# A change to a kernel

A Trainium2 kernel in raw Bass. Each change is traced through the code before it is run; then its result is given, and at the end why.

## The inputs

From the reference program:

~~~python
D_MODEL = 1024
BATCH = 1
SEQ = 1024
DEPTH = 1
GLA_HEADS = 4
GLA_DK = 64
GLA_DV = 128
GLA_GATE_RANK = 16
GLA_GATE_TAU = 16.0
GLA_CHUNK = 64
DIFF_HEADS = 4
DIFF_DK = 64
DIFF_DV = 2 * DIFF_DK
ROPE_DIM = DIFF_DK // 4
ROPE_THETA = 500000.0
Q_BLOCK = 128
MIX_WIDTH = GLA_HEADS * GLA_DV + DIFF_HEADS * DIFF_DV
IN_SPLITS = [
    GLA_HEADS * GLA_DK,
    GLA_HEADS * GLA_DK,
    GLA_HEADS * GLA_DV,
    GLA_GATE_RANK,
    GLA_HEADS * GLA_DV,
    2 * DIFF_HEADS * DIFF_DK,
    2 * DIFF_HEADS * DIFF_DK,
    DIFF_HEADS * DIFF_DV,
]
IN_WIDTH = int(sum(IN_SPLITS))
SPLIT_IDX = [int(v) for v in np.cumsum(IN_SPLITS)[:-1]]
PEER_HEADS = 8
PEER_NKEYS = 128
PEER_EXPERTS = PEER_NKEYS * PEER_NKEYS
PEER_QDIM = 256
PEER_TOPK = 16
PEER_TOKEN_BLOCK = 128
RMS_EPS = 1e-6
kernel_name = "hymba_gla_diffattn_peer_block"
_drawn_inputs = setup_inputs
def setup_inputs(seed: int = 0) -> dict:
    key = jax.random.key(seed)
    ks = jax.random.split(key, 24)
    f32 = jnp.float32
    L, D = DEPTH, D_MODEL
    nrm = lambda k, shape, sc: jax.random.normal(k, shape, f32) * sc
    x = jax.random.normal(ks[0], (BATCH, SEQ, D), f32)
    offsets = jax.random.randint(ks[1], (BATCH, 1), 0, 4096, dtype=jnp.int32)
    positions = (jnp.arange(SEQ, dtype=jnp.int32)[None, :] + offsets).astype(jnp.int32)
    return {
        "x": x,
        "positions": positions,
        "g_mix": 1.0 + nrm(ks[2], (L, D), 0.1),
        "w_in": nrm(ks[3], (L, D, IN_WIDTH), D ** -0.5),
        "w_gla_gate": nrm(ks[4], (L, GLA_GATE_RANK, GLA_HEADS * GLA_DK), GLA_GATE_RANK ** -0.5),
        "b_gla_gate": nrm(ks[5], (L, GLA_HEADS * GLA_DK), 0.1),
        "g_gla_out": 1.0 + nrm(ks[6], (L, GLA_DV), 0.1),
        "g_q": 1.0 + nrm(ks[7], (L, DIFF_DK), 0.1),
        "g_k": 1.0 + nrm(ks[8], (L, DIFF_DK), 0.1),
        "lambda_q1": nrm(ks[9], (L, DIFF_DK), 0.1),
        "lambda_k1": nrm(ks[10], (L, DIFF_DK), 0.1),
        "lambda_q2": nrm(ks[11], (L, DIFF_DK), 0.1),
        "lambda_k2": nrm(ks[12], (L, DIFF_DK), 0.1),
        "g_diff_sub": 1.0 + nrm(ks[13], (L, DIFF_DV), 0.1),
        "w_out": nrm(ks[14], (L, MIX_WIDTH, D), MIX_WIDTH ** -0.5),
        "g_ffn": 1.0 + nrm(ks[15], (L, D), 0.1),
        "w_peer_q": nrm(ks[16], (L, D, PEER_HEADS * PEER_QDIM), D ** -0.5),
        "peer_sub_keys": nrm(ks[17], (L, PEER_HEADS, 2, PEER_NKEYS, PEER_QDIM // 2), (PEER_QDIM // 2) ** -0.5),
        "peer_u": nrm(ks[18], (L, PEER_EXPERTS, D), D ** -0.5),
        "peer_v": nrm(ks[19], (L, PEER_EXPERTS, D), 0.5),
    }
def setup_inputs(seed=0):
    import zlib
    import numpy as np
    out = dict(_drawn_inputs(seed))
    spreads = {}
    factors = {'lambda_q1': 2.794, 'lambda_k1': 5.286}
    for name, (base, spread) in spreads.items():
        noise = np.random.default_rng([zlib.crc32(name.encode()), seed]).standard_normal(out[name].shape)
        drawn = base * np.exp(spread * noise) if base else spread * noise
        out[name] = __import__('jax').numpy.asarray(drawn.astype(out[name].dtype))
    for name, factor in factors.items():
        out[name] = (out[name] * factor).astype(out[name].dtype)
    return out
~~~

## The kernel

This version passes the check below. Parts that the changes do not touch are left out, as marked.

~~~python
import itertools
from contextlib import ExitStack
import numpy as np
import concourse.bass as bass
from concourse import mybir
F32 = mybir.dt.float32
F16 = mybir.dt.float16
BF16 = mybir.dt.bfloat16
I32 = mybir.dt.int32
U32 = mybir.dt.uint32
ALU = mybir.AluOpType
ACT = mybir.ActivationFunctionType
AX = mybir.AxisListType
P = 128
SEQ = 1024
D = 1024
KT = D // P
NT = SEQ // P
HALF = 512
GLA_H, GLA_DK, GLA_DV, GLA_RANK, GLA_TAU, CHUNK = 4, 64, 128, 16, 16.0, 64
# ... lines 21 to 26 left out
PEER_H, NKEYS, QDIM, TOPK = 8, 128, 256, 16
PICKS = PEER_H * TOPK
NS = 2
ND = NT - NS
DSEQ = ND * P
DHALF = DSEQ // 2
# ... lines 33 to 35 left out
BASE = 64
# ... lines 37 to 41 left out
    def step(self, ins):
        self.n += 1
        ins.then_inc(self.sem, 1)
# ... lines 45 to 49 left out
class Space:
# ... lines 51 to 54 left out
    def ps(self, name, shape, dt=F32):
        return self.ctx.enter_context(self.nc.psum_tensor(f"{self.tag}_{name}", shape, dt))
# ... lines 57 to 61 left out
class Constants:
    def __init__(self, nc, io, T, S):
        self.nc, self.io, self.T = nc, io, T
# ... lines 65 to 84 left out
        nc, io, T = self.nc, self.io, self.T
# ... lines 86 to 89 left out
        nc, io, T = self.nc, self.io, self.T
# ... lines 91 to 101 left out
        nc, T = self.nc, self.T
# ... lines 103 to 110 left out
        c.step(nc.gpsimd.affine_select(out=T.ident[:], in_=T.ident[:], compare_op=ALU.not_equal, fill=1.0,
                                       base=0, pattern=[[-1, P]], channel_multiplier=1))
        c.step(nc.gpsimd.affine_select(out=T.causal[:], in_=T.causal[:], compare_op=ALU.is_ge, fill=-1e30,
                                       base=0, pattern=[[-1, P]], channel_multiplier=1))
        c.step(nc.gpsimd.affine_select(out=T.tri[:], in_=T.tri[:], compare_op=ALU.is_ge, fill=0.0,
                                       base=0, pattern=[[1, P]], channel_multiplier=-1))
# ... lines 117 to 120 left out
        nc, T = self.nc, self.T
        dve.wait_ge(self.gain_loaded, 16)
        nc.vector.tensor_scalar(T.g_mix[:], T.g_mix[:], S_W, None, ALU.mult).then_inc(self.gain_ready, 1)
    def tables(self, dve):
        nc, T = self.nc, self.T
# ... lines 126 to 139 left out
        for part in (c1, c2, c3):
            c.link(nc.vector.scalar_tensor_tensor(flat, self.turns[:], -part, flat, ALU.mult, ALU.add))
# ... lines 142 to 152 left out
        nc, T = self.nc, self.T
# ... lines 154 to 158 left out
        nc, T = self.nc, self.T
# ... lines 160 to 163 left out
def split_mm(pe, out, a_hi, a_lo, b_hi, b_lo, first, last):
    pe.matmul(out, a_hi, b_hi, start=first, stop=False)
    pe.matmul(out, a_hi, b_lo, start=False, stop=False)
    return pe.matmul(out, a_lo, b_hi, start=False, stop=last)
COLS = [("qk", 0, 512), ("ga", 1024, GLA_RANK), ("gv", 512, 512), ("gr", 1040, 512), ("dq", 1552, 512),
        ("dk", 2064, 512), ("dv", 2576, 512)]
GA_T = SEQ // 4
# ... lines 171 to 181 left out
def project_in(nc, io, T):
    KVR = 4
    with ExitStack() as ctx:
        S = Space(nc, ctx, "a")
# ... lines 186 to 190 left out
        w_in = S.sb("w_in", [P, 2, 2, HALF])
        w_hi = S.sb("w_hi", [P, 2, KT, HALF], F16)
        w_lo = S.sb("w_lo", [P, 2, KT, HALF], F16)
        sq = S.sb("sq", [P, 2, HALF])
# ... lines 195 to 198 left out
        acc = [S.ps(f"acc{b}", [P, HALF]) for b in range(3)]
        spare = S.ps("spare", [P, HALF])
        turned = [S.ps(f"turned{b}", [P, KT, P]) for b in range(2)]
# ... lines 202 to 271 left out
        o_n = flat_cum[:, 0:2 * HALF].rearrange("p (b h v) -> p b h v", b=2, h=GLA_H)
        act_gla = gla_out(T)
        four = [gate[n // 2][:, n % 2 * HALF:(n % 2 + 1) * HALF] for n in range(4)]
# ... lines 275 to 330 left out
        def _(act):
# ... lines 332 to 389 left out
            for half in range(2):
                if half:
                    const.sines(act)
                for j in range(4):
                    r = 4 * half + j
                    act.wait_ge(acc_full, r + 1)
                    nc.scalar.activation(T.gqk[:, j, half * HALF:(half + 1) * HALF], acc[r % 3][:], ACT.Copy,
# ... lines 397 to 444 left out
        def _(dve):
# ... lines 446 to 459 left out
            def rope(x, c):
# ... lines 461 to 463 left out
                tmp = [x_in[:, 2 + n // 2, n % 2 * HALF:(n % 2 + 1) * HALF].rearrange(
# ... lines 465 to 520 left out
            def norms(t):
# ... lines 522 to 525 left out
                for h in range(GLA_H):
                    cols = slice(h * GLA_DV, (h + 1) * GLA_DV)
                    last = nc.vector.scalar_tensor_tensor(o_n[:, t % 2, h, :], o_s[:, t % 2, cols], oss[:, t, h:h + 1],
                                                          T.gr[:, t, cols], ALU.mult, ALU.mult)
# ... lines 530 to 537 left out
            for t in range(NT):
                dve.wait_ge(hi_done, t + 1)
                toks = slice(t * P, (t + 1) * P)
                nc.vector.scalar_tensor_tensor(T.act_lo[:, :, toks], turned[t % 2][:], S_ACT, T.act_hi[:, :, toks],
# ... lines 542 to 611 left out
        def _(pe):
# ... lines 613 to 640 left out
            def scores(t):
# ... lines 642 to 646 left out
                for h in range(GLA_H):
                    r = slice((h % 2) * GLA_DK, (h % 2 + 1) * GLA_DK)
                    toks = slice(t * P, (t + 1) * P)
                    last = pe.matmul(att[h % 2][:, h // 2, :], T.gqk[r, 2 + h // 2, toks], T.gqk[r, h // 2, toks],
                                     start=True, stop=True)
                last.then_inc(att_done, 1)
            def outputs(t):
                pe.wait_ge(masked, t + 1)
                if t:
                    pe.wait_ge(o_free, t)
                for h in range(GLA_H):
                    r = slice((h % 2) * GLA_DK, (h % 2 + 1) * GLA_DK)
                    last = pe.matmul(o[h % 2][:, h // 2, :], att_m[:, t % 2, h, :], T.gv[:, t, h * GLA_DV:(h + 1) * GLA_DV],
                                     start=True, stop=False)
                    for c in range(2):
                        toks = slice(t * P + c * CHUNK, t * P + (c + 1) * CHUNK)
                        last = pe.matmul(o[h % 2][c * CHUNK:(c + 1) * CHUNK, h // 2, :], T.gqk[r, h // 2, toks],
                                         state[r, 2 * t + c, h // 2, :], start=False, stop=True)
                last.then_inc(o_done, 1)
# ... lines 666 to 679 left out
            for half in range(2):
                if half:
                    pe.wait_ge(lo_done, NT)
                toks = slice(half * HALF, (half + 1) * HALF)
                for j in range(4):
# ... lines 685 to 687 left out
                    for k in range(KT):
                        last = split_mm(pe, acc[r % 3][:], w_hi[:, 0, k, j * P:(j + 1) * P],
                                        w_lo[:, 0, k, j * P:(j + 1) * P], T.act_hi[:, k, toks], T.act_lo[:, k, toks],
# ... lines 691 to 696 left out
            for r in range(4):
                n = first_result[1] + r
                pe.wait_ge(acc_free, BASE + n - 2)
                toks = slice(r * GA_T, (r + 1) * GA_T)
                for k in range(KT):
                    last = split_mm(pe, acc[n % 3][0:GLA_RANK, 0:GA_T], w_hi[:, 1, k, 0:GLA_RANK],
                                    w_lo[:, 1, k, 0:GLA_RANK], T.act_hi[:, k, toks], T.act_lo[:, k, toks],
                                    k == 0, k == KT - 1)
                last.then_inc(acc_full, 1)
            for c in range(2, len(COLS)):
                pe.wait_ge(w_lo_done, PIECES * (c + 1))
                for t in range(NT):
# ... lines 709 to 711 left out
                    toks = slice(t * P, (t + 1) * P)
                    for k in range(KT):
                        last = split_mm(pe, acc[n % 3][:], T.act_hi[:, k, toks], T.act_lo[:, k, toks],
# ... lines 715 to 724 left out
                    for n in tile_of(slot, OUTPUTS):
                        outputs(n)
                    for n in tile_of(slot, TURNS_O):
                        turn_output(n)
                if COLS[c][0] == "gv":
                    pe.wait_ge(acc_free, BASE + first_result[2])
                    for ct in range(2):
                        for half in range(2):
                            toks = slice(half * HALF, (half + 1) * HALF)
                            last = pe.matmul(gate[ct][:, toks], T.w_gate[:, ct * P:(ct + 1) * P], ga[:, toks],
# ... lines 735 to 739 left out
def tile_at(step, first):
    b, off = divmod(step - first, DIFF_H)
# ... lines 742 to 754 left out
def diff_attention(nc, io, T):
    SCALE = DIFF_DK ** -0.5
    with ExitStack() as ctx:
        S = Space(nc, ctx, "d")
# ... lines 759 to 771 left out
        ring = [S.ps(f"ring{b}", [P, SEQ]) for b in range(3)]
        a_ps = S.ps("a_ps", [P, HALF])
        o = S.ps("o", [P, DIFF_DV])
# ... lines 775 to 777 left out
        def qk_of(b, n):
            return ring[buffers["qk", b][0]][:, n * HALF:(n + 1) * HALF].rearrange("p (h t) -> p h t", h=DIFF_H)
        def turned_of(b):
            return ring[buffers["turn", b][0]][:, 0:HALF].rearrange("p (h t) -> p h t", h=DIFF_H)
# ... lines 782 to 828 left out
        def _(pe):
            pe.wait_ge(mask_ready, 2)
            def take(*what):
# ... lines 832 to 834 left out
                elif had and had[0] == "qk":
                    pe.wait_ge(qk_lo, 2 * had[1] + 2)
                elif had:
# ... lines 838 to 844 left out
            def scores(u, m):
# ... lines 846 to 852 left out
                for k0 in range(0, keys, HALF):
                    k1 = min(keys, k0 + HALF)
                    toks = slice(b * P, (b + 1) * P)
                    split_mm(pe, sc[:, k0:k1], q_hi[r, h, toks], q_lo[r, h, toks], k_hi[r, h, k0:k1],
# ... lines 857 to 948 left out
        def _(dve):
            c = Chain(dve, vec_step)
            def qk_low(b):
                toks = slice(b * P, (b + 1) * P)
                for n, (hi, lo) in enumerate(((q_hi, q_lo), (k_hi, k_lo))):
                    dve.wait_ge(qk_hi, 2 * b + n + 1)
                    nc.vector.scalar_tensor_tensor(lo[:, :, toks], qk_of(b, n), S_ACT, hi[:, :, toks], ALU.mult,
# ... lines 956 to 985 left out
            def turned_lo(b):
                dve.wait_ge(hi_done, b + 1)
                toks = slice(b * P, (b + 1) * P)
                nc.vector.scalar_tensor_tensor(T.act_lo[:, DIFF_H:2 * DIFF_H, toks], turned_of(b), T.g_sub[:, 0:1],
                                               T.act_hi[:, DIFF_H:2 * DIFF_H, toks], ALU.mult,
# ... lines 991 to 1006 left out
def project_out(nc, io, T):
    with ExitStack() as ctx:
        S = Space(nc, ctx, "o")
# ... lines 1010 to 1013 left out
        def normed_tile(t):
            return T.xs[:, t, :] if t < NS else xs[:, t % 2, :]
# ... lines 1016 to 1018 left out
        acc = [S.ps(f"acc{b}", [P, D]) for b in range(2)]
        turned = [S.ps(f"turned{b}", [P, KT, P]) for b in range(2)]
# ... lines 1021 to 1054 left out
        def _(pe):
            def project(t):
                if t >= 2:
                    pe.wait_ge(h_done, t - 1)
                toks = slice(t * P, (t + 1) * P)
                for k in range(KT):
                    if t == 0:
                        pe.wait_ge(w_lo_done, k + 1)
                    for half in range(2):
                        cols = slice(half * HALF, (half + 1) * HALF)
                        last = split_mm(pe, acc[t % 2][:, cols], T.act_hi[:, k, toks], T.act_lo[:, k, toks],
                                        w_hi[:, k, cols], w_lo[:, k, cols], k == 0, k == KT - 1)
# ... lines 1067 to 1095 left out
        def _(dve):
# ... lines 1097 to 1101 left out
            for t in range(NT + 1):
# ... lines 1103 to 1112 left out
                if t:
                    dve.wait_ge(hi_done, t)
                    toks = slice((t - 1) * P, t * P)
                    nc.vector.scalar_tensor_tensor(T.act_lo[:, :, toks], turned[(t - 1) % 2][:], S_ACT,
                                                   T.act_hi[:, :, toks], ALU.mult, ALU.subtract).then_inc(lo_done, 1)
S_U = 64.0
EARLY_R = 2
EARLY_S = 4
EARLY_RING = 2
ROWS = 5
SPREAD_JOBS = 0
BLOCK = 64
NBLOCK = DSEQ // BLOCK
# ... lines 1126 to 1128 left out
N_RETRIEVE = sum(HEAD_TILES)
N_EARLY = N_RETRIEVE + EARLY_S * NBLOCK
class EarlyTiles:
    def __init__(self, nc, io, T, S, ring, first, count):
        self.nc, self.T, self.ring = nc, T, ring
        rows = io.peer_u[0, first * P:(first + count) * P, :]
        self.u_rows = rows.rearrange("(c b p) d -> c b p d", b=ring, p=P)
        self.kept_rows = T.kept[first * P:(first + count) * P, :].rearrange("(c b p) t -> c b p t", b=ring, p=P)
# ... lines 1137 to 1141 left out
        self.u_ps = S.ps("u_ps", [P, KT, P])
        self.hid = [S.ps(f"hid{b}", [P, HALF])[:, 0:DHALF] for b in range(2)]
# ... lines 1144 to 1147 left out
        self.u_lo_done = S.sem("u_lo_done")
        self.hid_done = S.sem("hid_done")
        self.gelu_done = S.sem("gelu_done")
# ... lines 1151 to 1153 left out
    def prime_scalar(self, act):
        act.sem_inc(self.u_all_done, BASE)
        act.sem_inc(self.gelu_done, BASE)
        for b in range(self.ring):
            act.sem_inc(self.kept[b], BASE)
    def prime_gpsimd(self, pool):
        pool.sem_inc(self.u_lo_done, BASE)
    def load(self, sp, c, b, again=True):
# ... lines 1162 to 1164 left out
    def keep(self, queue, c, b):
        queue.wait_ge(self.gelu_done, BASE + 2 * (c * self.ring + b) + 2)
# ... lines 1167 to 1170 left out
    def turn(self, pe, c, b):
        pe.wait_ge(self.u_loaded[b], c * 16 + 16)
        pe.wait_ge(self.u_all_done, BASE + c * self.ring + b)
        for k in range(KT):
            last = pe.transpose(self.u_ps[:, k, :], self.u_in[b][:, k * P:(k + 1) * P], self.T.ident[:])
        last.then_inc(self.u_turned, 1)
    def split(self, act, c, b):
# ... lines 1178 to 1180 left out
        self.nc.scalar.activation(self.u_hi[b][:], self.u_ps[:], ACT.Copy, scale=S_U).then_inc(self.u_hi_done, 1)
        act.wait_ge(self.u_lo_done, BASE + n)
        self.nc.scalar.activation(self.u_all[:], self.u_ps[:], ACT.Copy, scale=S_U).then_inc(self.u_all_done, 1)
    def low(self, pool, c, b):
# ... lines 1185 to 1187 left out
        self.nc.gpsimd.tensor_tensor(self.u_lo[b][:], self.u_all[:], self.u_hi[b][:],
                                     ALU.subtract).then_inc(self.u_lo_done, 1)
    def hidden(self, pe, c, b, half):
        n = c * self.ring + b
        if half == 0:
            pe.wait_ge(self.u_lo_done, BASE + n + 1)
        pe.wait_ge(self.gelu_done, BASE + 2 * (n - 1) + half + 1)
        toks = slice(NS * P + half * DHALF, NS * P + (half + 1) * DHALF)
        for k in range(KT):
            last = split_mm(pe, self.hid[half], self.u_hi[b][:, k, :], self.u_lo[b][:, k, :],
                            self.T.act_hi[:, k, toks], self.T.act_lo[:, k, toks], k == 0, k == KT - 1)
        last.then_inc(self.hid_done, 1)
    def gelu(self, act, c, b, half):
# ... lines 1201 to 1204 left out
        self.nc.scalar.activation(self.gel[b][:, half * DHALF:(half + 1) * DHALF], self.hid[half], ACT.Gelu,
                                  scale=1.0 / (S_U * S_ACT)).then_inc(self.gelu_done, 1)
# ... lines 1207 to 1210 left out
def retrieve(nc, io, T):
    with ExitStack() as ctx:
        S = Space(nc, ctx, "r")
# ... lines 1214 to 1229 left out
        part = S.sb("part", [P, 2, NT * TOPK], U32)
# ... lines 1231 to 1240 left out
        bank = [S.ps(f"bank{r}", [P, 4, NKEYS]) for r in range(4)]
# ... lines 1242 to 1286 left out
        def _(pe):
            E.prime_tensor(pe)
            def queries(h, slot, first=False, sets=(0, 1)):
                pe.wait_ge(w_lo_done, h + 1)
                for m, half in ((m, half) for m in sets for half in range(2)):
                    r = 2 * m + half
                    if first:
# ... lines 1294 to 1296 left out
                    toks, cols = slice(half * HALF, (half + 1) * HALF), slice(m * P, (m + 1) * P)
                    for k in range(KT):
                        last = split_mm(pe, bank[r][:].rearrange("p a b -> p (a b)"), w_hi[slot][:, k, cols],
                                        w_lo[slot][:, k, cols], T.act_hi[:, k, toks], T.act_lo[:, k, toks],
# ... lines 1301 to 1315 left out
            for m in range(2):
                queries(0, 0, first=True, sets=(m,))
# ... lines 1318 to 1331 left out
            for n in range(3):
                for g in range(2):
# ... lines 1334 to 1336 left out
                    for j in range(ND // 2):
                        last = pe.transpose(bank[r % 4][:, j, :], picked[n][:, NS + ND // 2 * g + j, :], T.ident[:])
                    last.then_inc(all_turned, 1)
        @block.scalar
        def _(act):
# ... lines 1342 to 1347 left out
            def queries_out(h, sets=(0, 1)):
                for m, half in ((m, half) for m in sets for half in range(2)):
                    r = 2 * m + half
                    act.wait_ge(q_done, 4 * h + r + 1)
                    nc.scalar.activation(q_t[:, m, half * HALF:(half + 1) * HALF],
                                         bank[r][:].rearrange("p a b -> p (a b)"), ACT.Copy,
                                         scale=UNSCALE).then_inc(q_out, 1)
            def scores_out(h, first=False, sets=(0, 1)):
                if not first:
# ... lines 1357 to 1370 left out
            for m in range(2):
                queries_out(0, sets=(m,))
                scores_out(0, first=True, sets=(m,))
# ... lines 1374 to 1390 left out
            for r in range(6):
                act.wait_ge(all_turned, r + 1)
                n, g = r // 2, r % 2
                nc.scalar.activation(T.picked_t[n][:, g * DHALF:(g + 1) * DHALF], bank[r % 4][:, 0:ND // 2].rearrange(
# ... lines 1395 to 1426 left out
        def _(dve):
# ... lines 1428 to 1432 left out
            def top16(c, groups):
# ... lines 1434 to 1438 left out
                for step in range(4):
                    for g, rows in enumerate(groups):
# ... lines 1441 to 1443 left out
                        for v, w, o, i in rows:
                            if step == 0:
                                c.step(nc.vector.max(o[:, 0:8], v))
                            elif step == 1:
                                c.step(nc.vector.max_index(i[:, 0:8], o[:, 0:8], v))
                                c.step(nc.vector.match_replace(w, o[:, 0:8], v, FLOOR))
                            elif step == 2:
# ... lines 1451 to 1471 left out
            for h in range(PEER_H):
# ... lines 1473 to 1496 left out
                c.step(nc.vector.tensor_scalar(part[:, 0, :], pos[:], 3, None, ALU.logical_shift_right))
                c.step(nc.vector.tensor_scalar(part[:, 1, :], pos[:], 2, None, ALU.logical_shift_right))
                c.step(nc.vector.tensor_copy(pos_f[:], pos[:]))
                c.wait()
                c.step(nc.vector.tensor_scalar(row[0][:], part[:, 0, :], -1.0, 0.0, ALU.add, ALU.max))
# ... lines 1502 to 1505 left out
                c.link(nc.vector.scalar_tensor_tensor(row[1][:], part[:, 1, :], -6.0, row[0][:], ALU.add, ALU.max))
# ... lines 1507 to 1523 left out
            nc.vector.scalar_tensor_tensor(T.row_index[:], picked[0][:, 0:NS, :], float(NKEYS), picked[1][:, 0:NS, :],
                                           ALU.mult, ALU.add)
            nc.vector.tensor_copy(T.row_weight[:], picked[2][:, 0:NS, :])
BANK_T = 4
S_G = 1024.0
def spread_weights(nc, io, T):
    RING = 4
    STEPS = BLOCK // BANK_T
    with ExitStack() as ctx:
        S = Space(nc, ctx, "e")
# ... lines 1534 to 1542 left out
        tab = [S.ps(f"tab{r}", [P, BANK_T, P]) for r in range(RING)]
# ... lines 1544 to 1549 left out
        F = T.first
# ... lines 1551 to 1561 left out
        def _(dve):
# ... lines 1563 to 1574 left out
            for n in range(ALL):
                s, r = n % STEPS, n % RING
                toks = slice(n * BANK_T, (n + 1) * BANK_T)
                def each(x):
                    return lanes(x[:, toks], 1, P, P, BANK_T)
                nc.vector.tensor_tensor(same[s % 2][:], iota[:], each(key2), ALU.is_equal).then_inc(same_done, 1)
                dve.wait_ge(spread, BASE - RING + 1 + n)
                nc.vector.tensor_tensor(right[r][:], lanes(T.iota[:], 1, P, BANK_T, P),
                                        lanes(key1_t[:, toks], 2, P, BANK_T, P), ALU.is_equal)
# ... lines 1584 to 1586 left out
                for q in range(SPREAD_JOBS * n // ALL, SPREAD_JOBS * (n + 1) // ALL):
                    row_job(q)
            for b in range(2):
                dve.wait_ge(next_hi, b + 1)
                nc.vector.scalar_tensor_tensor(F.u_lo[b][:], E.u_ps[:], S_U, F.u_hi[b][:], ALU.mult,
                                               ALU.subtract).then_inc(next_lo, 1)
        @block.tensor
        def _(pe):
            E.prime_tensor(pe)
            pe.sem_inc(spread, BASE)
            def step(blk, last):
                for s in range(STEPS):
                    n, r = blk * STEPS + s, s % RING
                    pe.wait_ge(built, n + 1)
                    pe.wait_ge(out, BASE - RING + 1 + n)
                    for j in range(BANK_T):
                        for part in range(2):
                            mm = pe.matmul(tab[r][:, j, :], left[r][:, part, :, j], right[r][:, j, :],
                                           start=part == 0, stop=part == 1)
                    mm.then_inc(spread, 1)
                    if s in HALVES:
                        b, half = HALVES[s]
                        if half == 0 and b + 1 < EARLY_S:
                            E.turn(pe, *ring_at(blk, b + 1))
                        elif half == 0 and not last:
                            E.turn(pe, *ring_at(blk + 1, 0))
                        E.hidden(pe, *ring_at(blk, b), half)
            E.turn(pe, 0, 0)
            with pe.Fori(0, NBLOCK - 1) as blk:
                step(blk, False)
            step(NBLOCK - 1, True)
            def turn(b):
                for k in range(KT):
                    last = pe.transpose(E.u_ps[:, k, :], F.u_in[b][:, k * P:(k + 1) * P], T.ident[:])
# ... lines 1621 to 1625 left out
            pe.wait_ge(E.gelu_done, BASE + 2 * EARLY_S * NBLOCK)
            for half in range(2):
                toks = slice(NS * P + half * DHALF, NS * P + (half + 1) * DHALF)
                for k in range(KT):
                    last = split_mm(pe, E.hid[half], F.u_hi[0][:, k, :], F.u_lo[0][:, k, :], T.act_hi[:, k, toks],
                                    T.act_lo[:, k, toks], k == 0, k == KT - 1)
                last.then_inc(next_hidden, 1)
        @block.scalar
        def _(act):
# ... lines 1635 to 1638 left out
            def step(blk, last):
                for s in range(STEPS):
                    n, r = blk * STEPS + s, s % RING
                    slot, at = s // (STEPS // 2), s % (STEPS // 2) * BANK_T
                    if at == 0:
                        act.wait_ge(stored[slot], BASE + blk * 16)
                    act.wait_ge(spread, BASE + 1 + n)
                    nc.scalar.activation(stage[slot][:, :, at:at + BANK_T],
                                         tab[r][:].rearrange("p t i -> p i t"), ACT.Copy).then_inc(out, 1)
                    if s in HALVES:
                        b, half = HALVES[s]
                        if half == 0 and b + 1 < EARLY_S:
                            E.split(act, *ring_at(blk, b + 1))
                        elif half == 0 and not last:
                            E.split(act, *ring_at(blk + 1, 0))
                        E.gelu(act, *ring_at(blk, b), half)
            E.split(act, 0, 0)
            with act.Fori(0, NBLOCK - 1) as blk:
                step(blk, False)
            step(NBLOCK - 1, True)
            for b in range(2):
                act.wait_ge(next_turned, b + 1)
                nc.scalar.activation(F.u_hi[b][:], E.u_ps[:], ACT.Copy, scale=S_U).then_inc(next_hi, 1)
            for half in range(2):
                act.wait_ge(next_hidden, half + 1)
                nc.scalar.activation(F.gel[0][:, half * DHALF:(half + 1) * DHALF], E.hid[half], ACT.Gelu,
                                     scale=1.0 / (S_U * S_ACT))
        @block.gpsimd
        def _(pool):
# ... lines 1668 to 1677 left out
            for n in range(BLOCKS_TILES):
                E.low(pool, *ring_at(n // EARLY_S, n % EARLY_S))
                upto = SPREAD_JOBS * (n + 1) // BLOCKS_TILES + ROWS if SPREAD_JOBS or n + 1 == BLOCKS_TILES else 0
# ... lines 1681 to 1683 left out
            for b in range(ROWS):
                pool.wait_ge(row_loaded[b], 16 * (SPREAD_JOBS // ROWS + 1))
        @block.sync
        def _(sp):
            def step(blk, last):
                for b in range(EARLY_S):
                    if b + EARLY_RING + 1 < EARLY_S or not last:
                        E.load(sp, *ring_at(blk, b + EARLY_RING + 1))
                    E.keep(sp, *ring_at(blk, b))
                    if b % (EARLY_S // 2) == EARLY_S // 2 - 1:
                        slot = b // (EARLY_S // 2)
                        sp.wait_ge(out, BASE + blk * STEPS + (slot + 1) * (STEPS // 2))
                        sp.dma_start(T.dense.rearrange("(c b) j r -> c b j r", b=2)[blk, slot],
                                     stage[slot][:].rearrange("p i t -> p (i t)")).then_inc(stored[slot], 16)
# ... lines 1698 to 1700 left out
            for b in range(2):
                rows = slice((N_EARLY + b) * P, (N_EARLY + b + 1) * P)
                sp.dma_start(F.u_in[b][:], io.peer_u[0, rows, :]).then_inc(next_loaded, 16)
            with sp.Fori(0, NBLOCK - 1) as blk:
                step(blk, False)
            step(NBLOCK - 1, True)
            for b in range(2):
                rows = slice((N_EARLY + 2 + b) * P, (N_EARLY + 3 + b) * P)
                sp.wait_ge(next_turned, b + 1)
                sp.dma_start(F.u_in[b][:], io.peer_u[0, rows, :]).then_inc(next_loaded, 16)
            for slot in range(2):
                sp.wait_ge(stored[slot], BASE + 16 * NBLOCK)
            sp.wait_ge(next_loaded, 64)
            E.all_kept(sp, EARLY_S * NBLOCK)
S_A = 64.0
GROUP = 4
NE = NKEYS
def experts(nc, io, T):
    LOOP = 2 * GROUP
    LATE = (NE - N_EARLY) // LOOP
    TURNS = NE // LOOP
    with ExitStack() as ctx:
        S = Space(nc, ctx, "f")
        v_in = [S.sb(f"v_in{b}", [P, D]) for b in range(2)]
        g_in = [S.sb(f"g_in{b}", [P, NTB, GROUP * TB]) for b in range(2)]
        u_in, u_hi, u_lo, gel = T.first.u_in, T.first.u_hi, T.first.u_lo, T.first.gel
        a_hi = [[S.sb(f"a_hi{g}{j}", [P, DSEQ], F16) for j in range(GROUP)] for g in range(2)]
        a_lo = [[S.sb(f"a_lo{g}{j}", [P, DSEQ], F16) for j in range(GROUP)] for g in range(2)]
        v_hi = [[S.sb(f"v_hi{g}{j}", [P, D], F16) for j in range(GROUP)] for g in range(2)]
        v_lo = [[S.sb(f"v_lo{g}{j}", [P, D], F16) for j in range(GROUP)] for g in range(2)]
# ... lines 1731 to 1737 stand in the diff
        u_loaded = [S.sem(f"u_loaded{b}") for b in range(2)]
        gel_loaded = [S.sem(f"gel_loaded{b}") for b in range(2)]
        u_turned = S.sem("u_turned")
        u_hi_done = S.sem("u_hi_done")
        u_lo_done = S.sem("u_lo_done")
        hid_done = S.sem("hid_done")
        gelu_done = S.sem("gelu_done")
        stored = S.sem("stored")
        y_done = S.sem("y_done")
        v_hi_done = S.sem("v_hi_done")
        a_hi_done = S.sem("a_hi_done")
        a_done = S.sem("a_done")
        a_lo_done = S.sem("a_lo_done")
        y_added = S.sem("y_added")
        v_lo_done = S.sem("v_lo_done")
        row_loaded = [S.sem(f"row_loaded{b}") for b in range(ROWS)]
        row_used = S.sem("row_used")
        row_gelu = S.sem("row_gelu")
        row_a_done = S.sem("row_a_done")
        block = ctx.enter_context(nc.Block())
# ... lines 1758 to 1770 stand in the diff
        def _(sp):
            u_v = io.peer_u[0, N_EARLY * P:NE * P, :].rearrange("(c m p) d -> c m p d", m=LOOP, p=P)
            kept_v = T.kept.rearrange("(c m p) t -> c m p t", m=LOOP, p=P)
            out_v = io.out[0].rearrange("(t p) d -> p t d", p=P)
            def step(c, view, early=False, first=False):
                at, count = (0, N_EARLY) if early else (N_EARLY, NE - N_EARLY)
                v_v = io.peer_v[0, at * P:(at + count) * P, :].rearrange("(c m p) d -> c m p d", m=LOOP, p=P)
                g_v = T.dense[:, :, at * TB:(at + count) * TB].rearrange("b j (c g r) -> c g j b r", g=2,
                                                                              r=GROUP * TB)
                def load_g(g, n):
                    sp.wait_ge(a_done, BASE + n - GROUP)
                    sp.dma_start(g_in[g][:], g_v[view, g]).then_inc(g_loaded[g], 16)
                def load_u(n, m):
                    sp.wait_ge(u_turned, BASE + n - 1)
                    sp.dma_start(u_in[m % 2][:], u_v[view, m]).then_inc(u_loaded[m % 2], 16)
                for m in range(LOOP):
                    n = c * LOOP + m
                    if m % GROUP == 0:
                        load_g(m // GROUP, n)
                    if early:
                        sp.wait_ge(a_lo_done, BASE + n - 1)
                        sp.dma_start(gel[m % 2][:], kept_v[view, m]).then_inc(gel_loaded[m % 2], 16)
                    elif first and 2 <= m < LOOP - 2:
                        load_u(n + 2, m + 2)
                    elif not first:
                        load_u(n, m)
                    sp.wait_ge(v_lo_done, BASE + n - 1)
                    sp.dma_start(v_in[m % 2][:], v_v[view, m]).then_inc(v_loaded[m % 2], 16)
            for b in range(2):
                sp.sem_inc(u_loaded[b], 32)
            step(0, 0, first=True)
            with sp.Fori(1, LATE) as c:
                step(c, c)
            with sp.Fori(0, TURNS - LATE) as e:
                step(e + LATE, e, early=True)
            for t in range(NT):
# ... lines 1807 to 1813 stand in the diff
        def _(pe):
            pe.sem_inc(u_turned, BASE + 2)
            pe.sem_inc(hid_done, BASE + 1)
            pe.sem_inc(y_done, BASE)
            def turn(n, m):
                pe.wait_ge(u_loaded[m % 2], n * 8 + (16 - 8 * (m % 2)))
                pe.wait_ge(u_lo_done, BASE + n)
                for k in range(KT):
                    last = pe.transpose(u_ps[:, k, :], u_in[m % 2][:, k * P:(k + 1) * P], T.ident[:])
                last.then_inc(u_turned, 1)
            def hidden(n, m, between=None):
                pe.wait_ge(u_lo_done, BASE + n + 1)
                pe.wait_ge(gelu_done, BASE + n - 1)
                for half in range(2):
                    if half and between is not None:
                        turn(between, between)
                    toks = slice(NS * P + half * DHALF, NS * P + (half + 1) * DHALF)
                    for k in range(KT):
# ... lines 1832 to 1857 stand in the diff
            with pe.Fori(1, LATE - 1) as c:
                for m in range(LOOP):
# ... lines 1860 to 1870 stand in the diff
            act.sem_inc(u_hi_done, BASE + 2)
            act.sem_inc(v_hi_done, BASE)
            act.sem_inc(a_hi_done, BASE)
            def hi_u(n, m):
                act.wait_ge(u_turned, BASE + n + 1)
                act.wait_ge(hid_done, BASE + n - 1)
                nc.scalar.activation(u_hi[m % 2][:], u_ps[:], ACT.Copy, scale=S_U).then_inc(u_hi_done, 1)
            def hi_v(n):
                m = n % LOOP
                act.wait_ge(v_loaded[m % 2], 16 * (n // 2 + 1))
                nc.scalar.activation(v_hi[m // GROUP][m % GROUP][:], v_in[m % 2][:], ACT.Copy).then_inc(v_hi_done, 1)
            def gelu(n):
                m = n % LOOP
                act.wait_ge(hid_done, BASE + n + 1)
                act.wait_ge(a_lo_done, BASE + n - 1)
                nc.scalar.activation(gel[m % 2][:].rearrange("p (a t) -> p a t", a=2), hid[m % 2], ACT.Gelu,
                                     scale=1.0 / (S_U * S_ACT)).then_inc(gelu_done, 1)
            def hi_a(n):
                m = n % LOOP
                act.wait_ge(a_done, BASE + n + 1)
                nc.scalar.activation(a_hi[m // GROUP][m % GROUP][:], gel[m % 2][:], ACT.Copy).then_inc(a_hi_done, 1)
            def step(n):
                m = n % LOOP
                g, j = m // GROUP, m % GROUP
                early = n >= EARLY_FROM
                if 2 < n < EARLY_FROM - 1:
                    hi_u(n + 1, m + 1)
                if j == 0 and n >= LOOP:
                    act.wait_ge(y_done, BASE + YB * (n // GROUP - 1))
                if n > 2:
                    hi_v(n)
                if not early:
                    gelu(n)
                hi_a(n)
# ... lines 1905 to 1912 left out
            for n in range(2, NE):
                for i in range(NS):
                    if jobs_before(n - 1) < PICKS * (i + 1) <= jobs_before(n):
                        act.wait_ge(row_used, PICKS * (i + 1) - SPREAD_JOBS)
# ... lines 1917 to 1919 left out
        def _(pool):
            pool.sem_inc(v_lo_done, BASE)
            def fetch(q):
                table = io.peer_u[0] if q < UROWS else io.peer_v[0]
                tile, pick = place(q)
                pool.wait_ge(row_used, q - SPREAD_JOBS - ROWS + 1)
                nc.gpsimd.indirect_dma_start(
                    out=rows[q % ROWS][:], out_offset=None, in_=table,
                    in_offset=bass.IndirectOffsetOnAxis(ap=T.row_index[:, tile, pick:pick + 1], axis=0)).then_inc(
                        row_loaded[q % ROWS], 16)
            for n in range(NE):
                m = n % LOOP
                g, j = m // GROUP, m % GROUP
                pool.wait_ge(v_hi_done, BASE + n + 1)
                nc.gpsimd.tensor_tensor(v_lo[g][j][:], v_in[m % 2][:], v_hi[g][j][:],
                                        ALU.subtract).then_inc(v_lo_done, 1)
                for q in range(jobs_before(n) + ROWS, min(JOBS, jobs_before(n + 1) + ROWS)):
                    fetch(q)
        @block.vector
        def _(dve):
            dve.sem_inc(u_lo_done, BASE + 2)
            dve.sem_inc(a_done, BASE)
            dve.sem_inc(a_lo_done, BASE)
            dve.sem_inc(y_added, BASE)
            def lo_u(n, m):
                dve.wait_ge(u_hi_done, BASE + n + 1)
                nc.vector.scalar_tensor_tensor(u_lo[m % 2][:], u_ps[:], S_U, u_hi[m % 2][:], ALU.mult,
                                               ALU.subtract).then_inc(u_lo_done, 1)
# ... lines 1948 to 1956 stand in the diff
                row = rows[q % ROWS][:]
                if q >= SPREAD_JOBS + ROWS:
                    dve.wait_ge(row_loaded[q % ROWS], 16 * ((q - SPREAD_JOBS) // ROWS))
                if q < UROWS:
                    nc.vector.scalar_tensor_tensor(row, row, 1.0, T.xs[:, tile, :], ALU.mult, ALU.mult,
                                                   accum_out=row_hid[:, tile, pick:pick + 1]).then_inc(row_used, 1)
                    return
                if pick == 0:
                    dve.wait_ge(row_gelu, tile + 1)
                    nc.vector.tensor_tensor(row_a[:, tile, :], row_hid[:, tile, :], T.row_weight[:, tile, :],
                                            ALU.mult).then_inc(row_a_done, 1)
                    dve.wait_ge(row_a_done, tile + 1)
                else:
                    dve.wait_ge(row_used, q - SPREAD_JOBS)
                nc.vector.scalar_tensor_tensor(T.h[:, tile, :], row, row_a[:, tile, pick:pick + 1], T.h[:, tile, :],
                                               ALU.mult, ALU.add).then_inc(row_used, 1)
            def step(n):
                m = n % LOOP
                g, j = m // GROUP, m % GROUP
                early = n >= EARLY_FROM
                jobs = iter(range(jobs_before(n), jobs_before(n + 1)))
                def row_jobs(count):
                    for q in itertools.islice(jobs, count):
                        row_job(q)
                if 2 < n < EARLY_FROM - 1:
                    lo_u(n + 1, m + 1)
                if not early:
                    row_jobs(4)
                if j == 0:
                    dve.wait_ge(g_loaded[g], n // LOOP * 16 + 16)
                if early:
                    dve.wait_ge(gel_loaded[m % 2], 16 * ((n - EARLY_FROM) // 2 + 1))
                else:
                    dve.wait_ge(gelu_done, BASE + n + 1)
                b = gel[m % 2][:].rearrange("p (b t) -> p b t", t=TB)
                nc.vector.scalar_tensor_tensor(
                    b, b, S_A / S_G, g_in[g][:].rearrange("p b (i t) -> p b i t", t=TB)[:, :, j, :], ALU.mult,
                    ALU.mult).then_inc(a_done, 1)
                y_too = n >= GROUP
                if y_too:
                    add_y(n // GROUP - 1, j * YS)
                row_jobs(1)
                dve.wait_ge(a_hi_done, BASE + n + 1)
                nc.vector.tensor_tensor(a_lo[g][j][:], gel[m % 2][:], a_hi[g][j][:], ALU.subtract).then_inc(a_lo_done, 1)
                for k in range(j * YS + 1, (j + 1) * YS):
                    if y_too:
                        add_y(n // GROUP - 1, k)
                    row_jobs(1)
                row_jobs(2)
            lo_u(2, 2)
            lo_u(3, 3)
            for n in range(NE):
                step(n)
            for k in range(YB):
                add_y(NE // GROUP - 1, k)
def allocate_constants(S):
    T = Names()
    T.ident = S.sb("ident", [P, P])
    T.iota = S.sb("iota", [P, P])
    T.mhalf = S.sb("mhalf", [P, 8])
    T.eps = S.sb("eps", [P, 8])
    T.g_mix = S.sb("g_mix", [P, KT])
    T.g_sub = S.sb("g_sub", [P, 1])
    T.b_gate = S.sb("b_gate", [P, 2])
    T.neg_lam = S.sb("neg_lam", [P, 1])
    T.act_hi = S.sb("act_hi", [P, KT, SEQ], F16)
    T.act_lo = S.sb("act_lo", [P, KT, SEQ], F16)
    return T
def allocate_diff(S, T):
    T.causal = S.sb("causal", [P, P])
    T.tri = S.sb("tri", [P, P])
    T.iota_i = S.sb("iota_i", [P, P], I32)
    T.g_gla = S.sb("g_gla", [P, GLA_DV])
    T.g_q = S.sb("g_q", [P, DIFF_DK])
    T.g_k = S.sb("g_k", [P, DIFF_DK])
    T.w_gate = S.sb("w_gate", [GLA_RANK, GLA_H * GLA_DK])
    T.sin = S.sb("sin", [P, NT, HROPE])
    T.cos = S.sb("cos", [P, NT, HROPE])
    T.dq = S.sb("dq", [P, NT, HALF])
    T.dk = S.sb("dk", [P, NT, HALF])
    T.dv = S.sb("dv", [P, NT, HALF])
def allocate_gla(S, T):
    T.gqk = S.sb("gqk", [P, 4, SEQ])
    T.cum = S.sb("cum", [P, 2, SEQ])
    T.gv = S.sb("gv", [P, NT, HALF])
# ... lines 2042 to 2044 left out
def allocate_gr(S, T):
    T.gr = S.sb("gr", [P, NT, HALF], side="right")[:]
    flat = T.gr.rearrange("p t n -> p (t n)")
    T.w_peer = flat[:, 0:KT * QDIM].rearrange("p (k c) -> p k c", k=KT)
    T.keys = flat[:, KT * QDIM:].rearrange("p (n k) -> p n k", n=NSET)
# ... lines 2050 to 2057 left out
def hybrid_block(nc, io):
    dense = nc.dram_tensor("dense_weights", [NTB, NKEYS, NKEYS * TB], F32, kind="Internal").ap()
    kept = nc.dram_tensor("early_tiles", [N_EARLY * NKEYS, DSEQ], F32, kind="Internal").ap()
    with ExitStack() as whole, ExitStack() as peer, ExitStack() as out:
        T = allocate_constants(Space(nc, whole, "p"))
        T.dense, T.kept = dense, kept
# ... lines 2064 to 2071 left out
        S = Space(nc, whole, "p")
        T.h = S.sb("h", [P, NT, D])
        T.xs = S.sb("xs", [P, NS, D])
        T.row_index = S.sb("row_index", [P, NS, PICKS], U32)
        T.row_weight = S.sb("row_weight", [P, NS, PICKS])
        T.row_hid = S.sb("row_hid", [P, NS, PICKS])
        stage(nc, project_out, io, T)
        out.close()
        with ExitStack() as picks:
# ... lines 2081 to 2085 left out
            T.first = allocate_first(Space(nc, whole, "x"))
# ... lines 2087 to 2107 left out
~~~

## The check

Each version is built for the chip and then run in the instruction-level simulator with its race detector on. The run must end, and the outputs must be finite and agree with the reference within bounds. A version can fail by a data race, a semaphore race, a deadlock, NaN or inf, wrong values, a read of memory that it has not written, or a refusal by the build. The simulator fills memory that was never written with NaN and refuses most reads of bytes that still belong to an earlier tile.

## Change 1, to the kernel above

~~~diff
--- before.py
+++ after.py
@@ -1731,7 +1731,8 @@
         rows, row_hid = T.first.rows, T.row_hid
         row_a = S.sb("row_a", [P, NS, PICKS])
         u_ps = S.ps("u_ps", [P, KT, P])
-        hid = [S.ps(f"hid{b}", [P, 2, HALF])[:, :, 0:DHALF] for b in range(2)]
+        hid_banks = [S.ps(f"hid{b}", [P, 2, HALF]) for b in range(2)]
+        hid = [banks[:, :, 0:DHALF] for banks in hid_banks]
         y = [S.ps(f"y{b}", [P, HALF]) for b in range(2)]
         v_loaded = [S.sem(f"v_loaded{b}") for b in range(2)]
         g_loaded = [S.sem(f"g_loaded{b}") for b in range(2)]
@@ -1758,13 +1759,23 @@
         YB = ND * (D // HALF)
         YS = YB // GROUP
         y_place = [(k // 2, k % 2) for k in range(YB)]
+        RESIDENT = LATE * LOOP // GROUP - 1
+        LAST = NE // GROUP - 1
+        resident = [u_ps[:].rearrange("p k c -> p (k c)")[:, h * HALF:(h + 1) * HALF] for h in range(2)] + [
+            hid_banks[b][:, h, :] for b in range(2) for h in range(2)]
+        def y_bank(k, stay):
+            if not stay:
+                return y[k % 2][:]
+            return resident[k // 2] if k % 2 else y[k // 2 % 2][:]
+        def added(group_n, k):
+            return YB * RESIDENT + YB // 2 * (group_n - RESIDENT) + (k + 1) // 2
         UROWS = NS * PICKS
         JOBS = 2 * UROWS
         EARLY_FROM = LATE * LOOP
-        LATE_JOBS = JOBS - SPREAD_JOBS - 2 * N_EARLY
+        LATE_JOBS = JOBS - SPREAD_JOBS - 5 * N_EARLY // 2
         def jobs_before(n):
             late, early = min(n, EARLY_FROM), max(n - EARLY_FROM, 0)
-            return min(JOBS, SPREAD_JOBS + LATE_JOBS * max(late - GROUP, 0) // (EARLY_FROM - GROUP) + 2 * early)
+            return min(JOBS, SPREAD_JOBS + LATE_JOBS * max(late - GROUP, 0) // (EARLY_FROM - GROUP) + 5 * early // 2)
         def place(q):
             return q % UROWS // PICKS, q % PICKS
         @block.sync
@@ -1807,7 +1818,7 @@
                 if t < NS:
                     sp.wait_ge(row_used, UROWS - SPREAD_JOBS + PICKS * (t + 1))
                 else:
-                    sp.wait_ge(y_added, BASE + YB * (NE // GROUP - 1) + 2 * (t - NS) + 2)
+                    sp.wait_ge(y_added, BASE + added(LAST, 0) + 2 * (t - NS) + 2)
                 sp.dma_start(out_v[:, t, :], T.h[:, t, :]).then_inc(stored, 16)
             sp.wait_ge(stored, 16 * NT)
         @block.tensor
@@ -1832,26 +1843,36 @@
                         last = split_mm(pe, hid[m % 2][:, half, :], u_hi[m % 2][:, k, :], u_lo[m % 2][:, k, :],
                                         T.act_hi[:, k, toks], T.act_lo[:, k, toks], k == 0, k == KT - 1)
                 last.then_inc(hid_done, 1)
-            def outputs(group_n, g, part):
+            def outputs(group_n, g, part, stay=False, start=True, stop=False):
                 if part == 0:
                     pe.wait_ge(a_lo_done, BASE + GROUP * (group_n + 1))
                     pe.wait_ge(v_lo_done, BASE + GROUP * (group_n + 1))
                 for k in range(part * YS, (part + 1) * YS):
                     t, half = y_place[k]
-                    pe.wait_ge(y_added, BASE + YB * group_n + k - 1)
+                    held = stay and k % 2 == 1
+                    if not stay:
+                        pe.wait_ge(y_added, BASE + YB * group_n + k - 1)
+                    elif stop and k >= 4:
+                        pe.wait_ge(y_added, BASE + added(LAST, 0) + k - 3)
+                    elif not held:
+                        pe.wait_ge(y_added, BASE + added(group_n, k) - 1)
+                    elif start and k == 1:
+                        pe.wait_ge(gelu_done, BASE + EARLY_FROM)
+                        pe.wait_ge(u_lo_done, BASE + EARLY_FROM)
                     for j in range(GROUP):
                         toks, cols = slice(t * P, (t + 1) * P), slice(half * HALF, (half + 1) * HALF)
-                        last = split_mm(pe, y[k % 2][:], a_hi[g][j][:, toks], a_lo[g][j][:, toks],
-                                        v_hi[g][j][:, cols], v_lo[g][j][:, cols], j == 0, j == GROUP - 1)
+                        last = split_mm(pe, y_bank(k, stay), a_hi[g][j][:, toks], a_lo[g][j][:, toks],
+                                        v_hi[g][j][:, cols], v_lo[g][j][:, cols], j == 0 and (start or not held),
+                                        j == GROUP - 1 and (stop or not held))
                     last.then_inc(y_done, 1)
-            def step(c, m, y_too=True, u_too=True, early=False):
+            def step(c, m, y_too=True, u_too=True, early=False, first=False):
                 n = c * LOOP + m
                 if u_too and not early:
                     turn(n + 1, m + 1)
                 if not early:
                     hidden(n, m)
                 if y_too:
-                    outputs(2 * c + m // GROUP - 1, (m // GROUP + 1) % 2, m % GROUP)
+                    outputs(2 * c + m // GROUP - 1, (m // GROUP + 1) % 2, m % GROUP, stay=early, start=first or not early)
             hidden(1, 1, between=2)
             for m in range(2, LOOP):
                 step(0, m, y_too=m >= GROUP)
@@ -1860,11 +1881,13 @@
                     step(c, m)
             for m in range(LOOP):
                 step(LATE - 1, m, u_too=m < LOOP - 1)
-            with pe.Fori(LATE, TURNS) as c:
+            for m in range(LOOP):
+                step(LATE, m, early=True, first=m < GROUP)
+            with pe.Fori(LATE + 1, TURNS) as c:
                 for m in range(LOOP):
                     step(c, m, early=True)
             for part in range(GROUP):
-                outputs(NE // GROUP - 1, 1, part)
+                outputs(LAST, 1, part, stay=True, start=False, stop=True)
         @block.scalar
         def _(act):
             act.sem_inc(gelu_done, BASE + 1)
@@ -1948,9 +1971,15 @@
             def add_y(group_n, k):
                 t, half = y_place[k]
                 cols = slice(half * HALF, (half + 1) * HALF)
+                stay = group_n >= RESIDENT
+                if stay and k % 2 and group_n < LAST:
+                    return
                 dve.wait_ge(y_done, BASE + YB * group_n + k + 1)
-                dve.wait_ge(y_added, BASE + YB * (group_n - 1) + k + 1)
-                nc.vector.scalar_tensor_tensor(T.h[:, NS + t, cols], y[k % 2][:], 1.0 / S_A, T.h[:, NS + t, cols],
+                if group_n <= RESIDENT or k % 2:
+                    dve.wait_ge(y_added, BASE + YB * (min(group_n, RESIDENT) - 1) + k + 1)
+                else:
+                    dve.wait_ge(y_added, BASE + added(group_n - 1, k) + 1)
+                nc.vector.scalar_tensor_tensor(T.h[:, NS + t, cols], y_bank(k, stay), 1.0 / S_A, T.h[:, NS + t, cols],
                                                ALU.mult, ALU.add).then_inc(y_added, 1)
             def row_job(q):
                 tile, pick = place(q)
~~~

### Trace

Step 1. The diff, hunk by hunk.
- `hid_banks` names the two whole [P, 2, 512] PSUM tensors; `hid` is the same 384-column view as before.
- New names: `RESIDENT`, `LAST`, `resident` (six bank views over `u_ps` and `hid_banks`), `y_bank`, `added`. The row-job rate in the early part goes from 2 to 5/2 per tile.
- The sync engine's final wait on `y_added` uses `added`.
- `outputs` gets `stay`, `start`, `stop`: new waits on `y_added`, `gelu_done`, `u_lo_done`, new banks and new start/stop flags.
- Turn `LATE` is peeled from the tensor loop; the last group runs with `stay=True, start=False, stop=True`.
- `add_y` skips odd k in resident groups before the last, with new `y_added` counts and a new bank.

Step 2. PSUM space and shapes. `u_ps` is 8 x 128 fp32 = 4 KiB, 2 banks; `hid_banks` is 2 x 4 KiB, 4 banks; `y` is 2 banks. The total is 8, as before. `resident[0..1]` are columns 0:512 and 512:1024 of `u_ps`, each exactly one bank; `resident[2..5]` are `hid_banks[b][:, h, :]`, one bank each. Odd k = 1, 3, ..., 11 give indices 0..5 and even k give `y[k // 2 % 2]`. Every output is [128, 512] fp32, one bank, which a matmul may write.

Step 3. Which groups stay? YB = 12, YS = 3, LAST = 31. N_EARLY is 48 plus a left-out `HEAD_TILES` sum, so L stands for LATE and R = 2L - 1. At c = L, m < 4, the group is 2L + 0 - 1 = R, with `first=True`; m = 4..7 gives R + 1 with `first=False`. The loop from L + 1 to 15 covers R + 2 to 30, and the tail covers 31 with g = 1, the parity of 31. So every group from R up has `stay`, exactly once. On the vector side `stay = group_n >= RESIDENT` selects the same groups, so both engines name the same bank.

Step 4. Do the resident banks accumulate properly? In group R at odd k, j = 0, start is `j == 0 and (start or not held)` = True. The Trainium skill's PSUM page says the first flag clears the written bits of the entire bank over the quadrants written and overwrites; all 128 partitions and 512 columns are covered, including columns 384:512 of the hid banks that were never written. In groups R + 1 to 31 the flag is False for held k, so the bits are set and the data adds. Even k has start True each time. Stop is True for a held k only at j = 3 of group 31. Does anything else write these banks meanwhile? `if not early:` guards `hidden`, and `u_too and not early` guards `turn`; neither runs after turn L - 1. The accumulation survives.

Step 5. Are the old readers of the resident banks finished when group R writes them? At k = 1 the chain of branches reaches `elif start and k == 1`. `gelu_done` starts at BASE + 1 for tile 0 and stands at BASE + n + 1 after `gelu(n)`, so BASE + EARLY_FROM means `gelu(EARLY_FROM - 1)` has read its bank. `u_lo_done` starts at BASE + 2; `lo_u` runs for tiles 2, 3 and then 4 to EARLY_FROM - 1, reaching BASE + EARLY_FROM. `lo_u` waits on `u_hi_done`, so the scalar read of `u_ps` is covered too. Later k sit behind those waits on the same queue. Earlier tensor writes to those banks complete in program order. No stale reader remains.

Step 6. Could those waits deadlock? Part 0 already waits for `a_lo_done` at BASE + 4(R + 1) = BASE + EARLY_FROM, and that `a_lo` follows the last gelu and the last `lo_u` in the vector's work. They are met at once.

Step 7. Reuse of `y`. Does `added` count correctly? Groups 0..R-1 give 12R adds; each resident group before the last gives six; `(k + 1) // 2` is the number of even k below k.
- Group R, k = 0, `y[0]`: last used by group R - 1, k = 10. Wait 12R - 1 covers eleven adds, through k = 10.
- Group R, k = 2, `y[1]`: last used by k = 11. Wait 12R covers it.
- k = 4 reuses k = 0's bank: 12R + 1. k = 10 reuses k = 6's: 12R + 4, covering k = 0, 2, 4, 6.
- Group R + 1, k = 0: last use is k = 8; wait 12R + 5, its fifth add. k = 2 waits 12R + 6, covering k = 10.
- Group 31, A = added(31, 0): k = 0 waits A - 1, k = 2 waits A. k = 4 waits A + 1 (add 0), k = 6 waits A + 3 (adds 0, 1, 2), k = 8 A + 5, k = 10 A + 7. Since group 31 adds odd k too, the switch to k - 3 is right.
All are the exact add needed.

Step 8. Vector reads. `y_done` still rises for every k, so `BASE + YB * group_n + k + 1` means this product is complete. For T.h read-after-write: group R waits 12(R - 1) + k + 1, the add of (R - 1, k). A later even k waits added(g - 1, k) + 1, the same k one group earlier. In group 31 an odd k was last added in group R - 1, and `min(group_n, RESIDENT) - 1` gives that count. The vector is never left on an unordered T.h column. Its operands remain one PSUM input and one SBUF input, legal.

Step 9. Does a tensor wait look ahead of the vector? Group g, k = 4 needs add (g, 0), made in vector step 4(g + 1) before the `a_hi_done` wait. k = 6 needs add (g, 2), after `a_lo` of that step; the scalar step there waits `y_done` only for groups through g - 1. The gpsimd's `v_lo` does not wait on PSUM. For group 31, the adds come after `step(NE - 1)` and each lags the product by at least three. No cycle.

Step 10. Loop expressions. With c a loop value, `YB // 2 * (group_n - RESIDENT)` uses int times expression, subtraction and addition, all forms used by `YB * group_n` and `m // GROUP - 1`. The difference is at least 1. `stop`, `start` and `stay` are Python booleans, and `group_n <= RESIDENT` sits in a Python loop.

Step 11. Row jobs. The early rearranges by eight require whole turns, so N_EARLY is a multiple of 8 and 128 - EARLY_FROM = N_EARLY. At n = 128 the count is LATE_JOBS + 5 N_EARLY / 2 = JOBS = 512. An early step gets 2 or 3 jobs; its slots are 1 + 2 + 2 = 5. A late step has 9 slots and a lower rate than before. Does the ring hold? The gpsimd's fetches use the same `jobs_before`, keep five ahead, and wait for `row_used` q - 4. Fetches in its step n may wait for vector step n, but that step needs no `v_lo` later than n. `row_gelu` is tied to jobs 128 and 256, while the vector needs it at 256 and 384. The left-out scalar lines about it are unchanged.

Step 12. Final store. Tile t waits A + 2(t - 2) + 2: t = 2 gives A + 2, both halves; t = 7 gives A + 12, the final total. Each T.h tile is complete when read.

Step 13. Bank collisions. In group 31 the vector reads a resident bank only after its final `y_done`, and no later matmul targets it. With `y`, step 7 orders every rewrite. No scalar PSUM access is printed for early tiles.

Step 14. Weighing. No fault was found. The riskiest new access is the group R write at k = 1 into `u_ps`, closed by `pe.wait_ge(u_lo_done, BASE + EARLY_FROM)` beside the gelu wait; next is the mixed counting in group 31, closed by `added(LAST, 0) + k - 3`. The forecast is a pass.

Verdict before the run: it passes the check (chance of passing: 92 in 100).

### Result

The version passed the check. It also gave the right result on a Trainium2 chip.

## Why change 1 passed

A near version failed with a data race:

~~~text
PsumBankConflict: PSUM bank conflict (core 0): PE WRITE(f_y1) and the earlier DVE READ(f_y1) both use PSUM bank 7, partitions 0-31, and nothing orders them: the earlier instruction is DVE instruction #3650 and engine PE is only synchronized with DVE instructions through #3649.
[cut]
~~~

From that version to this one:

~~~diff
--- before.py
+++ after.py
@@ -1853,4 +1853,6 @@
                     if not stay:
                         pe.wait_ge(y_added, BASE + YB * group_n + k - 1)
+                    elif stop and k >= 4:
+                        pe.wait_ge(y_added, BASE + added(LAST, 0) + k - 3)
                     elif not held:
                         pe.wait_ge(y_added, BASE + added(group_n, k) - 1)
~~~

The easiest place to break is the last group, where `y` banks are reused while the vector queue goes back to adding every k. Write A for `added(LAST, 0)`, taken above BASE. In the earlier resident groups `add_y` returns for odd k, so each bank reuse is counted in even adds: `added(group_n, k) - 1`. Group 31 adds all twelve products, so add k raises `y_added` to A + k + 1.

`y_bank` gives k = 6 the bank `y[1]`, last read by add 2. That needs A + 3, which `added(LAST, 0) + k - 3` supplies. The near version lacks this branch and falls to the even-only formula: A + 3 - 1 = A + 2, covering adds 0 and 1 only. At k = 4 both formulas give A + 1, so k = 6 is the first to fall short. The message fits: PE writes `f_y1` after a DVE read of `f_y1`, with PE synchronized one instruction short, through #3649 and not #3650. The k values are likely, since the message does not print them. By the same count, k = 8 and k = 10 would get A + 3 and A + 4 instead of A + 5 and A + 7.

The deciding rule, from the PSUM skill page and the message, is that a matmul write and a vector read of one bank and quadrant must be ordered. The arithmetic comes from the code.

The trace in hindsight. The forecast was right. Step 7 decided it: it took group 31 separately and recounted k = 4, 6, 8, 10 as A + 1, A + 3, A + 5, A + 7, exactly the counts the near version misses from k = 6 on. Steps 4 and 5 close the resident banks by the start flags and by the waits on `gelu_done` and `u_lo_done`, step 8 the order of the adds. Step 3 left the `HEAD_TILES` sum symbolic, and step 11 rested on left-out scalar lines for `row_gelu`; for the tested run, the pass settles that doubt and step 9's about a cycle. The correct result on the chip is further evidence for these inputs.

To carry over. When a change makes one semaphore count only some of a loop's steps and a final group counts all of them again, recompute each bank-reuse wait for that group separately, through the last k, because a formula can agree at the first reuse and fall short at the next.
